# A change to a kernel

A Trainium2 kernel in raw Bass. Each change is traced through the code before it is run; then its result is given, and at the end why.

## The inputs

From the reference program:

~~~python
D_MODEL = 1024
BATCH = 1
SEQ = 512
DEPTH = 1
CHUNK = 64
Q_BLOCK = 128
TOKEN_BLOCK = 128
EPS = 1e-6
SB_HEADS = 8
SB_HEAD_DIM = 64
SB_WIDTH = SB_HEADS * SB_HEAD_DIM
MLA_HEADS = 8
MLA_NOPE_DIM = 64
MLA_ROPE_DIM = 32
MLA_QK_DIM = MLA_NOPE_DIM + MLA_ROPE_DIM
MLA_V_DIM = 64
MLA_Q_RANK = 384
MLA_KV_RANK = 256
MLA_WIDTH = MLA_HEADS * MLA_V_DIM
ROPE_THETA = 10000.0
MIX_WIDTH = SB_WIDTH + MLA_WIDTH
IN_SPLITS = (SB_WIDTH, 2 * SB_WIDTH, 3 * SB_WIDTH,
             3 * SB_WIDTH + MLA_Q_RANK,
             3 * SB_WIDTH + MLA_Q_RANK + MLA_KV_RANK)
IN_PROJ_WIDTH = 3 * SB_WIDTH + MLA_Q_RANK + MLA_KV_RANK + MLA_ROPE_DIM
PEER_HEADS = 8
PEER_N_KEYS = 128
PEER_N_EXPERTS = PEER_N_KEYS * PEER_N_KEYS
PEER_KEY_DIM = 256
PEER_HALF_DIM = PEER_KEY_DIM // 2
PEER_TOPK = 16
HEAD_DIM = 64
N_HEADS = D_MODEL // HEAD_DIM
ML_HEADS = N_HEADS // 4
FOX_HEADS = (N_HEADS - ML_HEADS) // 2
MOBA_HEADS = N_HEADS - ML_HEADS - FOX_HEADS
FOX_W = FOX_HEADS * HEAD_DIM
def setup_inputs(seed=0):
    out = dict(first_inputs(seed))
    for name, value in second_inputs(seed + 1).items():
        if name != "x":
            out[name + "_2"] = value
    return out
def setup_inputs(seed=0):
    import zlib
    import numpy as np
    out = dict(_drawn_inputs(seed))
    spreads = {}
    factors = {'attn_norm': 2.718,
     'cq_norm': 5.819,
     'ckv_norm': 3.772,
     'q_norm': 5.11,
     'k_norm': 5.144,
     'sb_out_norm': 5.322,
     'mla_out_norm': 5.332,
     'ffn_norm': 8.0,
     'peer_w_q': 5.248,
     'peer_sub_keys': 5.24,
     'peer_u': 5.77,
     'peer_v': 5.215,
     'b_ada_2': 7.261,
     'norm1_g_2': 8.0,
     'norm2_g_2': 22.819,
     'fox_f_bias_2': 25.389,
     'fox_q_g_2': 23.049,
     'fox_k_g_2': 25.532,
     'ml_conv_b_2': 64.0,
     'ml_i_bias_2': 64.0,
     'ml_f_bias_2': 43.493,
     'ml_h_g_2': 64.0,
     'moba_q_g_2': 24.601,
     'moba_k_g_2': 22.799,
     'ml_conv_w_2': 6.075}
    for name, (base, spread) in spreads.items():
        noise = np.random.default_rng([zlib.crc32(name.encode()), seed]).standard_normal(out[name].shape)
        drawn = base * np.exp(spread * noise) if base else spread * noise
        out[name] = __import__('jax').numpy.asarray(drawn.astype(out[name].dtype))
    for name, factor in factors.items():
        out[name] = (out[name] * factor).astype(out[name].dtype)
    return out
~~~

## The kernel

This version passes the check below. Parts that the changes do not touch are left out, as marked.

~~~python
from contextlib import ExitStack
import math
import numpy as np
import concourse.bass as bass
import concourse.mybir as mybir
F32 = mybir.dt.float32
F32R = mybir.dt.float32r
BF16 = mybir.dt.bfloat16
I32 = mybir.dt.int32
U32 = mybir.dt.uint32
ALU = mybir.AluOpType
ACT = mybir.ActivationFunctionType
AX = mybir.AxisListType.X
ds = bass.ds
P = 128
T = 512
TB = T // P
D = 1024
# ... lines 19 to 21 left out
SB_H, HD = 8, 64
SB_W = SB_H * HD
MLA_H, NOPE, ROPE, MLA_QK, MLA_V = 8, 64, 32, 96, 64
# ... lines 25 to 28 left out
PH, PK, PN, PD = 8, 16, 128, 128
ML_H, FOX_H, MOBA_H = 4, 6, 6
SM_H = FOX_H + MOBA_H
FOX_W, ML_W, MOBA_W = FOX_H * HD, ML_H * HD, MOBA_H * HD
# ... lines 33 to 43 left out
def program(nc, a, out):
    with ExitStack() as ctx:
        def sb(name, shape, dt=F32):
            return ctx.enter_context(nc.sbuf_tensor(name, shape, dt))
        def sb_twin(name, shape):
            offset = nc.sbuf_base
# ... lines 50 to 56 stand in the diff
        ident = sb("ident", [P, P])
# ... lines 58 to 68 left out
        GQ, GK = 2, 2 + SM_H
        gains = sb("gains", [P, GK + SM_H])
# ... lines 71 to 78 left out
        def view(start, *dims, of=None):
            n = math.prod(dims)
            assert start + n <= ARENA, (start, dims)
            ap = arena[:, start:start + n] if of is None else of[:, :]
            if len(dims) == 2:
                ap = ap.rearrange("p (a b) -> p a b", b=dims[1])
            if len(dims) == 3:
                ap = ap.rearrange("p (a b c) -> p a b c", b=dims[1], c=dims[2])
            return ap
# ... lines 88 to 122 left out
        def norm_T(tag, src, segments, dst, dstT, gain_cols=None, shift_cols=None, gain_row=None,
# ... lines 124 to 130 left out
            with nc.Block() as block:
# ... lines 132 to 140 left out
                def _(act):
# ... lines 142 to 152 left out
                    nc.scalar.activation(rstd[:, 0:ns, t], stat[:, 0:ns, t], ACT.Exp,
                                         scale=-0.5).then_inc(rstd_ready, 1)
# ... lines 155 to 210 left out
        def attention(tag, kind, heads, K, scratch, stage, q_gain, k_gain, v, dst, mask, kbias=None,
# ... lines 212 to 214 left out
            qT, kT = view(s0 + 768, 512), view(s0 + 1280, 512)
            probs = view(s0 + 1792, 2, 512)
            probsT = view(s0 + 2816, 2, 512)
# ... lines 218 to 220 left out
            q_ps, k_ps = psum[0], psum[1]
# ... lines 222 to 527 left out
        GT = 2 * P
        U_RING, V_RING, DIAG, Q_T, SC = 0, R * D, 2 * R * D, 2 * R * D + R * P, 2 * R * D + R * P + 2 * GT
        W_Q = SC + 2 * PH * 2 * PN
# ... lines 531 to 768 left out
        hT_flat = hT[:, :, :].rearrange("p k t -> p (k t)")
# ... lines 770 to 913 left out
        def after(engine, count, n):
            if n > 0:
                engine.wait_ge(count, n)
        (pads_zeroed, q_turned, k_turned, q_ready, k_ready, scored, logged, ready_for_exp, probs_ready, turned, turned_out,
         summed, stored) = attention_sems
        counts_from_zero(attention_sems)
# ... lines 920 to 931 stand in the diff
        peak, total, recip = sb("peak", [P, 2]), sb("total", [P, 2]), sb("recip", [P, 2])
        def unit_of(p, u):
            tb = 2 * p.group + u % 2
# ... lines 935 to 939 left out
        def head_due(p, slot, lead):
            at = slot + lead
            n = at // (2 * p.gap)
            return n + p.group * UNITS // 2 if at % (2 * p.gap) == 0 and 0 <= n < UNITS // 2 else None
        def head_bufs(p, head):
# ... lines 945 to 962 stand in the diff
            ins.then_inc(k_turned, 1)
        def copy_q(p, act, head):
            kind, h, n, qT, _ = head_bufs(p, head)
            K = MLA_QK if kind else HD
            act.wait_ge(pads_zeroed, p.group + 1)
            act.wait_ge(q_turned, head + 1)
            after(act, scored, 2 * (head - n) + 2)
            nc.scalar.activation(qT[0:K, :], p.q_ps[0:K, 0:GT], ACT.Copy,
                                 scale=gains[0:K, 0:1] if kind else float(HD) ** -0.5).then_inc(q_ready, 1)
        def copy_k(p, dve, head):
            kind, h, n, _, kT = head_bufs(p, head)
            K = MLA_QK if kind else HD
            dve.wait_ge(pads_zeroed, p.group + 1)
            dve.wait_ge(k_turned, head + 1)
# ... lines 977 to 982 left out
        def score(p, pe, u):
            kind, h, tb, n = unit_of(p, u)
            _, _, _, qT, kT = head_bufs(p, u // 2)
# ... lines 986 to 1005 left out
        def before_exp(p, dve, u):
# ... lines 1007 to 1021 left out
            nc.vector.tensor_tensor(p.work1[:, 0:n], s, p.work1[:, 0:n], ALU.subtract).then_inc(ready_for_exp, 1)
        def exponents(p, act, u):
            kind, h, tb, n = unit_of(p, u)
            act.wait_ge(ready_for_exp, u + 1)
            after(act, turned, u)
            if kind:
                after(act, stored, u - 1)
                nc.scalar.activation(p.probs[:, 0:n], p.s_ps[u % len(p.s_ps)][:, 0:n], ACT.Exp, bias=peak[:, u % 2:u % 2 + 1],
                                     accum_out=total[:, u % 2:u % 2 + 1]).then_inc(probs_ready, 1)
            else:
                nc.scalar.activation(p.probs[:, 0:n], p.work1[:, 0:n], ACT.Exp).then_inc(probs_ready, 1)
        def turn_probs(p, pe, u):
# ... lines 1034 to 1039 stand in the diff
        def copy_probs(p, engine, copy, u):
            kind, h, tb, n = unit_of(p, u)
            engine.wait_ge(turned, u + 1)
            after(engine, summed, u)
            copy(p.probsT[:, 0:n], p.t_ps[:, 0:n]).then_inc(turned_out, 1)
        def sum_values(p, pe, u):
# ... lines 1046 to 1052 stand in the diff
                ins = nc.tensor.matmul(p.o_ps, p.probsT[:, j * P:(j + 1) * P], v, start=(j == 0), stop=(j == tb))
            ins.then_inc(summed, 1)
        def store_out(p, dve, u):
            kind, h, tb, n = unit_of(p, u)
            dve.wait_ge(summed, u + 1)
            if kind:
# ... lines 1059 to 1061 left out
                nc.vector.tensor_scalar(rows[:, tb, SB_W + h * HD:SB_W + (h + 1) * HD], p.o_ps, r, None,
                                        ALU.mult).then_inc(stored, 1)
            else:
                nc.vector.tensor_copy(rows[:, tb, h * HD:(h + 1) * HD], p.o_ps).then_inc(stored, 1)
        hT_of = [hT_flat[:, g * KD * GT:(g + 1) * KD * GT].rearrange("p (k t) -> p k t", t=GT) for g in range(2)]
        att_a = att_places(0, 2, (0, 1, 2, 3, 4, 5, 6, 7),
                           [view(W_Q + i * GT, GT) for i in range(2)], [view(W_Q + 512 + i * GT, GT) for i in range(2)],
                           [view(W_Q + 1024 + i * GT, GT) for i in range(2)], [view(W_Q + 1536 + i * GT, GT) for i in range(2)],
# ... lines 1070 to 1076 stand in the diff
        A_SLOTS = range(-3, 2 * UNITS + 8)
        with nc.Block() as block:
# ... lines 1079 to 1086 left out
            def _(pe):
                for slot in A_SLOTS:
                    if (u := due(att_a, slot, 6)) is not None:
                        sum_values(att_a, pe, u)
                    if (u := due(att_a, slot, 4)) is not None:
                        turn_probs(att_a, pe, u)
# ... lines 1093 to 1099 stand in the diff
                for slot in A_SLOTS:
                    if (u := due(att_a, slot, 3)) is not None:
                        exponents(att_a, act, u)
                    if (u := due(att_a, slot, 1)) is not None:
# ... lines 1104 to 1118 left out
        w_q = view(W_Q, KD, 2 * PD)
        w_q_loaded, q_summed, q_copied = sem("w_q_loaded"), sem("q_summed"), sem("q_copied")
        sc_summed, sc_copied = sem("sc_summed"), sem("sc_copied")
# ... lines 1122 to 1194 left out
        q_T = view(Q_T, 2, GT)
        sc = view(SC, 2, PH, 2 * PN)
# ... lines 1197 to 1216 left out
        u_in = [sem(f"u_in{i}") for i in range(R)]
# ... lines 1218 to 1224 stand in the diff
        w_o_b_loaded = sem("w_o_b_loaded")
        B_TBS = range(2, 4)
        B0 = 4
        BE = B0 + att_b.gap * UNITS + 4
# ... lines 1229 to 1233 left out
        def dve_count(n):
# ... lines 1235 to 1270 stand in the diff
        X2, Y2 = PROJ_SB + 7680, PROJ_SB + 10752
        proj2_of = [view(PROJ_SB, 2, 3 * SM_W), view(12288, 2, 3 * SM_W)]
        mvo_of = [view(PROJ_SB + 4608, 2, 2 * ML_W), view(16896, 2, 2 * ML_W)]
        conv_k = view(PROJ_SB + 5632, 2, T)
# ... lines 1275 to 1280 left out
        late = hT_flat[:, 2048:4096]
# ... lines 1282 to 1300 left out
        TILES_2 = [(MV0, ML_W), (MO0, ML_W), (0, 384), (BQ0, 384), (384, 384), (BQ0 + 384, 384), (768, 384), (BQ0 + 768, 384),
# ... lines 1302 to 1313 left out
        w_2_loaded, in2_summed, in2_copied = [sem("w_2_even"), sem("w_2_odd")], sem("in2_summed"), sem("in2_copied")
# ... lines 1315 to 1318 left out
        g2_turned, cols_ready = sem("g2_turned"), sem("cols_ready")
# ... lines 1320 to 1325 left out
        def load_w_2(sync, t):
            if t == 8:
                sync.wait_ge(gates_zeroed, 1)
                for c0, n, at in ((FF0, FOX_H, 0), (MF0, ML_H, MF), (MI0, ML_H, NG + MF)):
                    sync.dma_start(w_g_a[:, :, at:at + n], w_in_2[:, :, c0:c0 + n]).then_inc(w_2_loaded[0], 16)
                sync.dma_start(w_mq_a, w_in_2[:, :, MQK0:MQK0 + ML_W]).then_inc(w_2_loaded[0], 16)
                return
            after(sync, in2_summed, t - 1)
            c0, n = TILES_2[t]
            sync.dma_start(tile_2(t), w_in_2[:, :, c0:c0 + n]).then_inc(w_2_loaded[t % 2], 16)
# ... lines 1336 to 1408 left out
        def gates_turn(pe, g, ps):
            r = slice(MF, MF + ML_H)
            pe.wait_ge(g2_floor, g + 1)
            for i, rows_of in enumerate((gate_of[g].top, gate_of[g].floor)):
                for b in range(2):
                    ins = nc.tensor.transpose(ps[:, (2 * i + b) * ML_H:(2 * i + b + 1) * ML_H],
                                              rows_of[r, (2 * g + b) * P:(2 * g + b + 1) * P], ident[r, r])
            ins.then_inc(g2_turned, 1)
        def gates_cols(dve, g, ps):
            dve.wait_ge(g2_turned, g + 1)
            nc.vector.tensor_copy(ml_cols.rearrange("p i b h -> p (i b h)"), ps[:, 0:4 * ML_H]).then_inc(cols_ready, 1)
# ... lines 1420 to 1422 left out
        def conv_sum(dve, g, j):
            src, o = conv_in_of[g], conv_out_of[g][:, j, :]
# ... lines 1425 to 1478 left out
        def o2_copy(act, g, k):
            act.wait_ge(y2_turned, KD * g + k + 1)
            nc.scalar.copy(hT_of[g][:, k, :], psum[4 + k % 4][:, 0:GT]).then_inc(y2_copied, 1)
# ... lines 1482 to 1487 left out
        def o2_add(dve, g, b, banks):
# ... lines 1489 to 1491 left out
            for half in range(2):
                c = slice(half * 512, (half + 1) * 512)
                nc.vector.tensor_tensor(rows[:, tb, c], banks[half][:, :], gate_row[:, c], ALU.mult)
            dve.drain()
# ... lines 1496 to 1503 stand in the diff
            p.U0, p.E0, p.H0, p.L0 = (2 + g) * UNITS, 2 * UNITS + 2 * SM_H * g, UNITS + SM_H * g, UNITS + 2 * ML_H * g
            return p
        def due2(p, slot, stage):
            at = slot - p.offsets[stage]
            return at // p.gap if at % p.gap == 0 and 0 <= at // p.gap < UNITS else None
        def head2_due(p, slot, lead):
            at = slot + lead
            return at // (2 * p.gap) if at % (2 * p.gap) == 0 and 0 <= at // (2 * p.gap) < SM_H else None
        def unit2(p, u):
            tb = 2 * p.g + u % 2
            return u // 2, tb, (tb + 1) * P, u // 2 >= SM_H
        def turn_head2(p, pe, h):
            if h == 0:
                pe.wait_ge(r2_scaled, 2 * p.g + 2)
            pe.wait_ge(q_ready, p.H0 + h)
            pe.wait_ge(k_ready, p.H0 + h)
            for b in range(2):
                ins = nc.tensor.transpose(p.q_ps[0:HD, b * P:(b + 1) * P], proj2_of[p.g][:, b, h * HD:(h + 1) * HD], ident[:, :])
            ins.then_inc(q_turned, 1)
            for tb in range(2 * p.g + 2):
                ins = nc.tensor.transpose(p.k_ps[0:HD, tb * P:(tb + 1) * P],
                                          proj2_of[tb // 2][:, tb % 2, SM_W + h * HD:SM_W + (h + 1) * HD], ident[:, :])
            ins.then_inc(k_turned, 1)
        def copy_q2(p, act, h):
            act.wait_ge(q_turned, p.H0 + h + 1)
# ... lines 1529 to 1539 stand in the diff
            t = slice(u % 2 * P, u % 2 * P + P)
            if u >= 2:
                if unit2(p, u - 2)[3]:
# ... lines 1543 to 1549 stand in the diff
                    pe.wait_ge(g2_done, p.g + 1)
                nc.tensor.matmul(s, conv_q_of[p.g][r, j, t], conv_k[r, j, 0:n], start=True, stop=True)
                o, m = p.decay_ps[u % 2][:, 0:n], MF + h - SM_H
                nc.tensor.matmul(o, ident[MF:MF + ML_H, m:m + 1].to_broadcast([ML_H, P]), gate_of[p.g].bias[MF:MF + ML_H, 0:n],
                                 start=True, stop=False)
            else:
                o = s
                pe.wait_ge(q_ready, p.H0 + h + 1)
                pe.wait_ge(k_ready, p.H0 + h + 1)
                if p.rows_in_k:
                    if h == 0:
                        pe.wait_ge(row_moved, 16 * SM_H)
# ... lines 1562 to 1599 left out
        def turn_probs2(p, pe, u):
            h, tb, n, ml = unit2(p, u)
            if ml:
                pe.wait_ge(ready_for_exp, p.U0 + u + 1)
            else:
                pe.wait_ge(probs_ready, p.E0 + u + 1)
            pe.wait_ge(turned_out, p.U0 + u)
# ... lines 1607 to 1609 left out
        def copy_probs2(p, engine, copy, u):
            h, tb, n, ml = unit2(p, u)
            engine.wait_ge(turned, p.U0 + u + 1)
            engine.wait_ge(summed, p.U0 + u)
            copy(p.probsT[:, 0:n], p.t_ps[:, 0:n]).then_inc(turned_out, 1)
        def sum_values2(p, pe, u):
# ... lines 1616 to 1625 stand in the diff
            r, t = recip2[:, u % 4:u % 4 + 1], total2[:, u % 4:u % 4 + 1]
            dve.wait_ge(summed, p.U0 + u + 1)
            if ml:
                nc.vector.scalar_tensor_tensor(out=r, in0=t, scalar=-1.0, in1=ml_cols[:, 1, u % 2, h - SM_H:h - SM_H + 1],
                                               op0=ALU.mult, op1=ALU.max)
                dve.drain()
                nc.vector.tensor_tensor(t, t, r, ALU.max)
# ... lines 1633 to 1642 stand in the diff
        U2 = I0 + 85
        Y0 = U2 + 3 * UNITS + 6
        O2_0 = Y0 + 10
# ... lines 1646 to 1651 stand in the diff
                if k == 0:
                    pe.wait_ge(b_normed, 8)
# ... lines 1654 to 1681 left out
                                           start=(kk == 0), stop=(kk == KD - 1))
# ... lines 1683 to 1703 stand in the diff
            if O2_0 <= slot < O2_0 + 2 * KD:
# ... lines 1705 to 1709 left out
        def block2_act(act, slot):
# ... lines 1711 to 1760 left out
            if (u := due2(att2_a, slot - U2, 3)) is not None:
                exponents2(att2_a, act, u)
            if (u := due2(att2_a, slot - U2, 1)) is not None:
# ... lines 1764 to 1769 stand in the diff
                gate_rms(act, 0)
            if Y0 + 1 <= slot < Y0 + 1 + KD:
                o2_copy(act, 0, slot - Y0 - 1)
        def block2_dve(dve, slot):
            if slot == 2:
                dve.wait_ge(b_squared, 8)
                nc.vector.tensor_scalar(stat[:, 0, 0:2], stat[:, 0, 0:2], 1.0 / D, EPS, ALU.mult, ALU.add).then_inc(b_mean, 1)
            if slot in (4, 5):
                b = slot - 4
                dve.wait_ge(b_rstd, 3)
                nc.vector.tensor_scalar(rows[:, b, :], x[:, b, :], rstd[:, 0, b:b + 1], None, ALU.mult).then_inc(b_normed, 1)
# ... lines 1781 to 1788 left out
            if slot == I0 + 7 * KD:
                dve.wait_ge(in2_summed, 7)
                nc.vector.memset(w_g_a, 0.0).then_inc(gates_zeroed, 1)
                dve.wait_ge(sc_copied, 2 * PH)
# ... lines 1793 to 1796 left out
                gates_add(dve, 0, psum[4])
# ... lines 1798 to 1804 stand in the diff
                conv_sum(dve, 0, slot - G0 - 8)
            if slot == G0 + 13:
                nc.vector.tensor_copy(conv_tail, conv_in_of[0][:, :, GT:])
            if (u := due2(att2_a, slot - U2, 7)) is not None:
# ... lines 1809 to 1816 stand in the diff
                gate_apply(dve, 0, ml_gain_a)
# ... lines 1818 to 1822 left out
        with nc.Block() as block:
            @block.sync
            def _(sync):
                for Q in range(1, PH + 1):
                    load_w_q(sync, Q)
                sync.wait_ge(stored, 2 * UNITS)
                for i, (k0, k1) in enumerate(((0, 6), (6, 8))):
                    sync.dma_start(w_o_b[i], w_o_all[:, k0:k1, :]).then_inc(w_o_b_loaded, 16)
                for Q in range(PH + 1, 2 * PH):
                    load_w_q(sync, Q)
                    if Q == PH + 2:
                        sync.wait_ge(o1_added, 4)
                        for name, col0, n, r0 in GATE_BIAS:
# ... lines 1836 to 1844 stand in the diff
                    load_w_out_a(sync, i)
            @block.gpsimd
            def _(pool):
# ... lines 1848 to 1854 left out
                for i in range(STEPS + 1):
                    for j in range(PK):
                        if i == 2 * PH + 5 and j == 0:
                            pool.wait_ge(q_copied, 2 * PH)
                            pool.wait_ge(sc_summed, 2 * PH)
# ... lines 1860 to 1875 left out
            def _(pe):
# ... lines 1877 to 1888 left out
                def in_background(slot):
                    if (u := due(att_b, slot, 6)) is not None:
                        sum_values(att_b, pe, u)
                    if (u := due(att_b, slot, 4)) is not None:
                        turn_probs(att_b, pe, u)
# ... lines 1894 to 1900 stand in the diff
                        n = slot - O1_0
# ... lines 1902 to 1909 left out
                            turn_h(k)
# ... lines 1911 to 1916 stand in the diff
                                                  ident[:, :])
                    ins.then_inc(b_turned, 1)
                def turn_h(k):
                    if k == 0:
                        pe.wait_ge(b_normed, 6)
# ... lines 1922 to 1927 left out
                for Q in range(3):
                    for c in range(2):
# ... lines 1930 to 1943 stand in the diff
            def _(act):
# ... lines 1945 to 1952 left out
                def spread(s, j):
# ... lines 1954 to 1958 left out
                    nc.scalar.activation(diag[:, m % R, :], ident[:, :], ACT.Copy,
                                         scale=coef[:, s % 2, j:j + 1]).then_inc(diag_ready, 1)
                def in_background(slot):
# ... lines 1962 to 1981 left out
                    if BE + 5 <= slot < BE + 5 + KD:
                        k = slot - BE - 5
                        act.wait_ge(b_turned, k + 1)
                        nc.scalar.activation(hT_of[1][:, k, :], psum[4 + k % 4][:, 0:GT], ACT.Copy,
                                             scale=col("sb_out_norm", k)).then_inc(b_copied, 1)
# ... lines 1987 to 1991 left out
                    if slot == N4_0 + 2:
# ... lines 1993 to 1995 left out
                        nc.scalar.activation(rstd[:, 0, 2:4], stat[:, 0, 2:4], ACT.Exp, scale=-0.5).then_inc(b_rstd, 1)
                    if N4_0 + 5 <= slot < N4_0 + 5 + KD // 2:
# ... lines 1998 to 2012 stand in the diff
                            if j not in DVE_J:
# ... lines 2014 to 2023 stand in the diff
            def _(dve):
# ... lines 2025 to 2075 left out
                    nc.vector.tensor_scalar(share[:, s % TB, :], best_exp, best_sum, None, ALU.mult).then_inc(chosen, 1)
                    dve.drain()
# ... lines 2078 to 2087 stand in the diff
                    after(dve, diag_ready, pe_count((s - 1) * PK))
                    nc.vector.tensor_tensor(coef[:, s % 2, :], gelu, share[:, s % TB, :], ALU.mult).then_inc(coef_ready, 1)
                def add_value(s, j):
# ... lines 2091 to 2093 left out
                    nc.vector.scalar_tensor_tensor(out=x[:, tb, :], in0=v_ring[:, n % R, :], scalar=coef[:, s % 2, j:j + 1],
                                                   in1=x[:, tb, :], op0=ALU.mult, op1=ALU.add).then_inc(v_taken, 1)
                def add(tb):
                    dve.wait_ge(v_used, pe_count((tb + 1) * PH * PK))
# ... lines 2098 to 2102 left out
                def in_background(slot):
                    if (u := due(att_b, slot, 7)) is not None:
# ... lines 2105 to 2111 stand in the diff
                        for s in range(2):
                            nc.vector.tensor_scalar(stat[:, s, 2:4], stat[:, s, 2:4], 1.0 / SB_W, EPS, ALU.mult,
                                                    ALU.add).then_inc(b_mean, 1)
                    if slot in (BE + 3, BE + 4):
                        tb = 2 + slot - BE - 3
                        dve.wait_ge(b_rstd, 1)
                        for s, c0 in enumerate((0, SB_W)):
                            o = rows[:, tb, c0:c0 + 512]
                            nc.vector.tensor_scalar(o, o, rstd[:, s, tb:tb + 1], None, ALU.mult).then_inc(b_normed, 1)
# ... lines 2121 to 2128 left out
                    if slot in (N4_0 + 3, N4_0 + 4):
                        tb = 2 + slot - N4_0 - 3
                        dve.wait_ge(b_rstd, 2)
                        nc.vector.scalar_tensor_tensor(out=rows[:, tb, :], in0=x[:, tb, :], scalar=rstd[:, 0, tb:tb + 1],
                                                       in1=ffn_gain[:, :], op0=ALU.mult, op1=ALU.mult).then_inc(b_normed, 1)
# ... lines 2134 to 2139 left out
                for i in range(STEPS + 1):
                    s = i + AHEAD
                    for j in range(PK):
# ... lines 2143 to 2146 left out
                        if i >= 1 and j == 0:
                            weigh(i - 1)
                        if i >= 1 and j in DVE_J:
                            add_value(i - 1, j)
                        if i >= PH + 1 and i % PH == 1 and j == 2:
                            add(i // PH - 1)
                        if s < STEPS:
                            if j in (0, 2):
                                choose_half(s, j // 2)
# ... lines 2156 to 2209 left out
        with nc.Block() as block:
# ... lines 2211 to 2269 left out
            def _(dve):
# ... lines 2271 to 2276 left out
                for i in range(S0):
# ... lines 2278 to 2290 left out
                    if i == 8:
# ... lines 2292 to 2300 stand in the diff
        with nc.Block() as block:
# ... lines 2302 to 2336 left out
            def _(dve):
                gates_cols(dve, 1, psum[3])
                for slot in B_SLOTS:
                    if (u := due2(att2_b, slot, 7)) is not None:
                        store_out2(att2_b, dve, u)
                    if (u := due2(att2_b, slot, 5)) is not None:
                        copy_probs2(att2_b, dve, nc.vector.tensor_copy, u)
# ... lines 2344 to 2350 stand in the diff
                def row_tile(k):
# ... lines 2352 to 2551 left out
~~~

## The check

Each version is built for the chip and then run in the instruction-level simulator with its race detector on. The run must end, and the outputs must be finite and agree with the reference within bounds. A version can fail by a data race, a semaphore race, a deadlock, NaN or inf, wrong values, a read of memory that it has not written, or a refusal by the build. The simulator fills memory that was never written with NaN and refuses most reads of bytes that still belong to an earlier tile.

## Change 1, to the kernel above

~~~diff
--- before.py
+++ after.py
@@ -50,7 +50,10 @@
             return sb(name, shape), nc.alloc_sbuf_tensor_at(name + "_r", shape, F32R, offset=offset)
         def sem(name):
             return ctx.enter_context(nc.semaphore(name))
-        psum = [ctx.enter_context(nc.psum_tensor(f"bank{i}", [P, 512], F32)) for i in range(8)]
+        psum = [ctx.enter_context(nc.psum_tensor(f"bank{i}", [P, 512], F32)) for i in range(2)]
+        h_ps = ctx.enter_context(nc.psum_tensor("h_ps", [P, D], F32))
+        psum += [h_ps[:, 0:512], h_ps[:, 512:1024]]
+        psum += [ctx.enter_context(nc.psum_tensor(f"bank{i}", [P, 512], F32)) for i in range(4, 8)]
         x = sb("x", [P, TB, D])
         rows, rows_r = sb_twin("rows", [P, TB, D])
         hT, hT_r = sb_twin("hT", [P, KD, T])
@@ -920,12 +923,12 @@
         UNITS = 4 * SB_H
         class Att:
             pass
-        def att_places(group, gap, offsets, sb_kT, mla_kT, sb_qT, mla_qT, s_ps, t_ps, o_ps, k_ps, q_ps, scratch, q_beside_o):
+        def att_places(group, gap, offsets, sb_kT, mla_kT, sb_qT, mla_qT, s_ps, t_ps, o_ps, k_ps, q_ps, scratch, shared):
             p = Att()
             p.group, p.gap, p.offsets = group, gap, offsets
             p.n_max = 2 * P * (group + 1)
             p.kT, p.qT = (sb_kT, mla_kT), (sb_qT, mla_qT)
-            p.q_beside_o = q_beside_o
+            p.shared = shared
             p.s_ps, p.t_ps, p.o_ps, p.k_ps, p.q_ps = s_ps, t_ps, o_ps, k_ps, q_ps
             p.work0, p.work1, p.probs, p.probsT = (scratch[:, i * p.n_max:(i + 1) * p.n_max] for i in range(4))
             return p
@@ -945,18 +948,23 @@
             kind, h = head // SB_H % 2, head % SB_H
             n = len(p.kT[kind])
             return kind, h, n, p.qT[kind][head % n], p.kT[kind][head % n]
-        def turn_head(p, pe, head):
+        def turn_q(p, pe, head):
             kind, h, _, _, _ = head_bufs(p, head)
             K = MLA_QK if kind else HD
-            if p.q_beside_o:
+            if p.shared:
                 after(pe, stored, 2 * head - 2)
             after(pe, q_ready, head)
-            after(pe, k_ready, head)
             for i in range(2):
                 tb = 2 * p.group + i
                 src = q_up[:, tb, h * K:(h + 1) * K] if kind else proj_sb[:, tb, h * K:(h + 1) * K]
                 ins = nc.tensor.transpose(p.q_ps[0:K, i * P:(i + 1) * P], src, ident[:, :])
             ins.then_inc(q_turned, 1)
+        def turn_k(p, pe, head):
+            kind, h, _, _, _ = head_bufs(p, head)
+            K = MLA_QK if kind else HD
+            after(pe, k_ready, head)
+            if p.shared:
+                after(pe, turned_out, 2 * head - 1)
             for tb in range(2 * p.group + 2):
                 src = k_full[:, tb, h * K:(h + 1) * K] if kind else proj_sb[:, tb, SB_W + h * K:SB_W + (h + 1) * K]
                 ins = nc.tensor.transpose(p.k_ps[0:K, tb * P:(tb + 1) * P], src, ident[:, :])
@@ -1034,6 +1042,8 @@
             kind, h, tb, n = unit_of(p, u)
             pe.wait_ge(probs_ready, u + 1)
             after(pe, turned_out, u)
+            if p.shared and (u + 1) // 2 + 1 <= UNITS:
+                pe.wait_ge(k_ready, (u + 1) // 2 + 1)
             for j in range(tb + 1):
                 ins = nc.tensor.transpose(p.t_ps[:, j * P:(j + 1) * P], p.probs[:, j * P:(j + 1) * P], ident[:, :])
             ins.then_inc(turned, 1)
@@ -1046,7 +1056,7 @@
             kind, h, tb, n = unit_of(p, u)
             pe.wait_ge(turned_out, u + 1)
             after(pe, stored, u)
-            if p.q_beside_o and u // 2 + 2 <= UNITS:
+            if p.shared and u // 2 + 2 <= UNITS:
                 pe.wait_ge(q_ready, u // 2 + 2)
             for j in range(tb + 1):
                 v = v_all[:, j, h * HD:(h + 1) * HD] if kind else proj_sb[:, j, 2 * SB_W + h * HD:2 * SB_W + (h + 1) * HD]
@@ -1070,7 +1080,7 @@
                            psum[0:2], psum[2], psum[3][:, 0:HD], psum[4], psum[5], hT_flat[:, 2048:4096], False)
         att_b = att_places(1, 4, (0, 1, 2, 3, 4, 5, 6, 7),
                            [view(Q_UP, 512)], [view(Q_UP + 512, 512)], [view(Q_UP + 1024, GT)], [view(Q_UP + 1280, GT)],
-                           psum[4:5], psum[5], psum[7][:, GT:GT + HD], psum[6], psum[7], hT_flat[:, 2048:4096], True)
+                           psum[4:5], psum[5], psum[7][:, GT:GT + HD], psum[5], psum[7], hT_flat[:, 2048:4096], True)
         w_o_all = a["w_o"][0].rearrange("(k p) n -> p k n", p=P)
         w_o_a = [view(SC, 4, D), view(0, 4, D)]
         w_o_loaded = sem("w_o_loaded")
@@ -1093,7 +1103,8 @@
                     if (u := due(att_a, slot, 0)) is not None:
                         score(att_a, pe, u)
                     if (head := head_due(att_a, slot, 3)) is not None:
-                        turn_head(att_a, pe, head)
+                        turn_q(att_a, pe, head)
+                        turn_k(att_a, pe, head)
             @block.scalar
             def _(act):
                 act.preload_act_table_set("natural_log_exp_and_others")
@@ -1218,7 +1229,7 @@
         v_in = [sem(f"v_in{i}") for i in range(R)]
         u_used, v_used, pre_ready, gelu_ready = sem("u_used"), sem("v_used"), sem("pre_ready"), sem("gelu_ready")
         coef_ready, diag_ready, y_added = sem("coef_ready"), sem("diag_ready"), sem("y_added")
-        v_taken = sem("v_taken")
+        v_taken, h_placed = sem("v_taken"), sem("h_placed")
         b_squared, b_mean, b_rstd, b_normed, b_turned, b_copied = norm_sems
         counts_from_zero(norm_sems)
         w_o_b = [view(PROJ_SB, 6, D), view(K_FULL, 2, D)]
@@ -1235,36 +1246,38 @@
             return n // PK * len(DVE_J) + sum(j < n % PK for j in DVE_J)
         def pe_count(n):
             return n - dve_count(n)
+        qs_ps = psum[6]
         def query_due(i):
             if i < PH - 3:
-                return i + 3
-            return i - 13 + PH if 0 <= i - 13 < PH else None
+                return [(i + 3, 1)]
+            if 12 <= i < 16:
+                return [(PH + 2 * (i - 12), 0), (PH + 2 * (i - 12) + 1, 8)]
+            return []
         def query(pe, Q, c):
             pe.wait_ge(w_q_loaded, 16 * Q + 16)
-            after(pe, q_copied, Q)
+            after(pe, sc_copied, Q)
             if Q == PH and c == 0:
                 pe.wait_ge(b_copied, 2 * KD)
             for k in range(KD):
-                ins = nc.tensor.matmul(psum[2][:, c * GT:(c + 1) * GT], w_q[:, k, c * PD:(c + 1) * PD],
+                ins = nc.tensor.matmul(qs_ps[:, c * GT:(c + 1) * GT], w_q[:, k, c * PD:(c + 1) * PD],
                                        hT_of[Q // PH][:, k, :], start=(k == 0), stop=(k == KD - 1))
             ins.then_inc(q_summed, 1)
         def copy_query(act, Q):
             act.wait_ge(q_summed, 2 * Q + 2)
             after(act, sc_summed, Q)
-            nc.scalar.copy(q_T.rearrange("p c t -> p (c t)"), psum[2][:, :]).then_inc(q_copied, 1)
+            nc.scalar.copy(q_T.rearrange("p c t -> p (c t)"), qs_ps[:, :]).then_inc(q_copied, 1)
         def half_scores(pe, Q):
             pe.wait_ge(q_copied, Q + 1)
-            after(pe, sc_copied, Q)
             for i in range(2):
                 for c in range(2):
-                    ins = nc.tensor.matmul(psum[3][:, (2 * i + c) * PN:(2 * i + c + 1) * PN], q_T[:, c, i * P:(i + 1) * P],
+                    ins = nc.tensor.matmul(qs_ps[:, (2 * i + c) * PN:(2 * i + c + 1) * PN], q_T[:, c, i * P:(i + 1) * P],
                                            keysT[:, Q % PH + c * PH, :], start=True, stop=True)
             ins.then_inc(sc_summed, 1)
         def copy_scores(act, Q):
             act.wait_ge(sc_summed, Q + 1)
             if Q >= PH:
                 act.wait_ge(chosen, Q + 1)
-            nc.scalar.copy(sc[:, :, Q % PH, :], psum[3][:, :].rearrange("p (i n) -> p i n", i=2)).then_inc(sc_copied, 1)
+            nc.scalar.copy(sc[:, :, Q % PH, :], qs_ps[:, :].rearrange("p (i n) -> p i n", i=2)).then_inc(sc_copied, 1)
         C0 = 17 * PK + 3
         SM_QK = 2 * SM_W
         NG = 36
@@ -1496,8 +1509,10 @@
             nc.vector.tensor_tensor(x[:, tb, :], x[:, tb, :], rows[:, tb, :], ALU.add).then_inc(o2_added, 1)
         class Att2:
             pass
-        def att2_places(g, gap, offsets, q_lead, s_ps, decay_ps, t_ps, o_ps, k_ps, q_ps, qT, kT, probs, probsT, work0, rows_in_k):
+        def att2_places(g, gap, offsets, q_lead, s_ps, decay_ps, t_ps, o_ps, k_ps, q_ps, qT, kT, probs, probsT, work0, rows_in_k,
+                        o_beside_s):
             p = Att2()
+            p.o_beside_s = o_beside_s
             p.g, p.gap, p.offsets, p.q_lead, p.n_max = g, gap, offsets, q_lead, GT * (g + 1)
             p.s_ps, p.decay_ps, p.t_ps, p.o_ps, p.k_ps, p.q_ps = s_ps, decay_ps, t_ps, o_ps, k_ps, q_ps
             p.qT, p.kT, p.probs, p.probsT, p.work0, p.rows_in_k = qT, kT, probs, probsT, work0, rows_in_k
@@ -1529,11 +1544,14 @@
             act.wait_ge(scored, p.U0 + 2 * (h - len(p.qT)) + 2 if h >= len(p.qT) else p.U0)
             nc.scalar.activation(p.qT[h % len(p.qT)][0:HD, :], p.q_ps[0:HD, 0:GT], ACT.Copy,
                                  scale=gains[0:HD, GQ + h:GQ + h + 1]).then_inc(q_ready, 1)
-        def copy_k2(p, dve, h):
-            dve.wait_ge(k_turned, p.H0 + h + 1)
-            dve.wait_ge(scored, p.U0 + 2 * (h - len(p.kT)) + 2 if h >= len(p.kT) else p.U0)
-            nc.vector.tensor_scalar(p.kT[h % len(p.kT)][0:HD, :], p.k_ps[0:HD, 0:p.n_max], gains[0:HD, GK + h:GK + h + 1], None,
-                                    ALU.mult).then_inc(k_ready, 1)
+        def copy_k2(p, engine, scaled, h):
+            engine.wait_ge(k_turned, p.H0 + h + 1)
+            engine.wait_ge(scored, p.U0 + 2 * (h - len(p.kT)) + 2 if h >= len(p.kT) else p.U0)
+            scaled(p.kT[h % len(p.kT)][0:HD, :], p.k_ps[0:HD, 0:p.n_max], gains[0:HD, GK + h:GK + h + 1]).then_inc(k_ready, 1)
+        def scaled_dve(out, src, gain):
+            return nc.vector.tensor_scalar(out, src, gain, None, ALU.mult)
+        def scaled_act(out, src, gain):
+            return nc.scalar.activation(out, src, ACT.Copy, scale=gain)
         def score2(p, pe, u):
             h, tb, n, ml = unit2(p, u)
             s = p.s_ps[u % 2][:, 0:n]
@@ -1543,7 +1561,11 @@
                     pe.wait_ge(ready_for_exp, p.U0 + u - 1)
                 else:
                     pe.wait_ge(probs_ready, p.E0 + u - 1)
+            if p.o_beside_s and u >= 3:
+                pe.wait_ge(stored, p.U0 + u - 2)
             if ml:
+                if p.o_beside_s and u > 2 * SM_H:
+                    pe.wait_ge(logged, p.L0 + u - 2 * SM_H)
                 j, r = (h - SM_H) // 2, slice((h - SM_H) % 2 * HD, (h - SM_H) % 2 * HD + HD)
                 if h == SM_H:
                     pe.wait_ge(conv_ready, p.g + 1)
@@ -1616,10 +1638,15 @@
             h, tb, n, ml = unit2(p, u)
             pe.wait_ge(turned_out, p.U0 + u + 1)
             pe.wait_ge(stored, p.U0 + u)
+            if p.o_beside_s and u + 1 < UNITS:
+                if unit2(p, u + 1)[3]:
+                    pe.wait_ge(ready_for_exp, p.U0 + u + 2)
+                else:
+                    pe.wait_ge(probs_ready, p.E0 + u + 2)
             for j in range(tb + 1):
                 v = (mvo_of[j // 2][:, j % 2, (h - SM_H) * HD:(h - SM_H + 1) * HD] if ml else
                      proj2_of[j // 2][:, j % 2, SM_QK + h * HD:SM_QK + (h + 1) * HD])
-                ins = nc.tensor.matmul(p.o_ps, p.probsT[:, j * P:(j + 1) * P], v, start=(j == 0), stop=(j == tb))
+                ins = nc.tensor.matmul(p.o_ps[u % 2], p.probsT[:, j * P:(j + 1) * P], v, start=(j == 0), stop=(j == tb))
             ins.then_inc(summed, 1)
         def store_out2(p, dve, u):
             h, tb, n, ml = unit2(p, u)
@@ -1633,10 +1660,11 @@
                 dve.drain()
             nc.vector.reciprocal(r, t)
             dve.drain()
-            nc.vector.tensor_scalar(rows[:, tb, h * HD:(h + 1) * HD], p.o_ps, r, None, ALU.mult).then_inc(stored, 1)
-        att2_a = att2_places(0, 3, (0, 1, 2, 3, 4, 5, 6, 7), 2, [psum[4], psum[2]], [psum[4][:, GT:], psum[2][:, GT:]], psum[5],
-                             psum[3][:, 0:HD], psum[6], psum[7], [late[:, 1024:1280]], [late[:, 1280:1536]],
-                             [late[:, 256:512], late[:, 512:768]], late[:, 768:1024], late[:, 0:256], False)
+            nc.vector.tensor_scalar(rows[:, tb, h * HD:(h + 1) * HD], p.o_ps[u % 2], r, None, ALU.mult).then_inc(stored, 1)
+        att2_a = att2_places(0, 3, (0, 1, 2, 3, 4, 5, 7, 8), 2, psum[4:6], [psum[7]] * 2, psum[6],
+                             [psum[5][:, GT:GT + HD], psum[4][:, GT:GT + HD]], psum[7][:, GT:], psum[7],
+                             [late[:, 1024:1280]], [late[:, 1280:1536]],
+                             [late[:, 256:512], late[:, 512:768]], late[:, 768:1024], late[:, 0:256], False, True)
         I0 = 15
         G0 = I0 + 72
         R0 = I0 + 49
@@ -1646,6 +1674,7 @@
         def block2_pe(pe, slot):
             if slot == 1:
                 pe.wait_ge(b_copied, 2 * KD)
+                pe.wait_ge(sc_copied, 2 * PH)
                 gate_rows(pe, G1)
             if 6 <= slot < 6 + KD:
                 k = slot - 6
@@ -1683,21 +1712,18 @@
             if 0 <= t < 10 and k == KD - 1:
                 ins.then_inc(in2_summed, 1)
             if slot == G0 + 4:
-                pe.wait_ge(sc_copied, 2 * PH)
-                gates_turn(pe, 0, psum[3])
+                pe.wait_ge(in2_copied, 8)
+                gates_turn(pe, 0, psum[7])
             if (u := due2(att2_a, slot - U2, 6)) is not None:
-                if u == 0:
-                    pe.wait_ge(cols_ready, 1)
                 sum_values2(att2_a, pe, u)
             if (u := due2(att2_a, slot - U2, 4)) is not None:
                 turn_probs2(att2_a, pe, u)
             if (u := due2(att2_a, slot - U2, 0)) is not None:
-                if u == 1:
-                    pe.wait_ge(q_copied, 2 * PH)
                 score2(att2_a, pe, u)
             if (h := head2_due(att2_a, slot - U2, 4)) is not None:
                 if h == 0:
                     pe.wait_ge(in2_copied, 10)
+                    pe.wait_ge(cols_ready, 1)
                 turn_head2(att2_a, pe, h)
             if Y0 <= slot < Y0 + KD:
                 o2_turn(pe, 0, slot - Y0)
@@ -1764,6 +1790,7 @@
                 exp_decay2(att2_a, act, u)
             if (h := head2_due(att2_a, slot - U2, 2)) is not None:
                 copy_q2(att2_a, act, h)
+                copy_k2(att2_a, act, scaled_act, h)
             if slot == Y0:
                 gate_square(act, 0)
             if slot == Y0 + 2:
@@ -1798,7 +1825,7 @@
             if slot == G0 + 2:
                 gates_sum(dve, 0)
             if slot == G0 + 5:
-                gates_cols(dve, 0, psum[3])
+                gates_cols(dve, 0, psum[7])
             if slot in (G0 + 3, G0 + 4):
                 conv_sum(dve, 0, slot - G0 - 3)
             if slot in (G0 + 10, G0 + 11):
@@ -1809,8 +1836,6 @@
                 store_out2(att2_a, dve, u)
             if (u := due2(att2_a, slot - U2, 2)) is not None:
                 before_exp2(att2_a, dve, u)
-            if (h := head2_due(att2_a, slot - U2, 2)) is not None:
-                copy_k2(att2_a, dve, h)
             if slot == Y0 + 1:
                 gate_reduce(dve, 0)
             if slot == Y0 + 3:
@@ -1836,9 +1861,7 @@
                             sync.dma_start(gate_bias[r0:r0 + n, col0:col0 + 1], a[name].rearrange("o n -> n o")).then_inc(bias_loaded, 16)
                         for t in range(2):
                             load_w_2(sync, t)
-                    if Q == 2 * PH - 2:
-                        load_w_2(sync, 2)
-                for t in range(3, len(TILES_2)):
+                for t in range(2, len(TILES_2)):
                     load_w_2(sync, t)
                 sync.dma_start(ml_gain_a, a["ml_h_g_2"].to_broadcast([P, ML_W])).then_inc(ml_gain_loaded, 16)
                 for i in range(3):
@@ -1894,7 +1917,9 @@
                     if (u := due(att_b, slot, 0)) is not None:
                         score(att_b, pe, u)
                     if (head := head_due(att_b, slot, 4)) is not None:
-                        turn_head(att_b, pe, head)
+                        turn_q(att_b, pe, head)
+                    if (head := head_due(att_b, slot, 2)) is not None:
+                        turn_k(att_b, pe, head)
                     if BE + 5 <= slot < BE + 5 + KD:
                         turn_mixed(slot - BE - 5)
                     if O1_0 <= slot < O1_0 + 2 * KD:
@@ -1911,6 +1936,7 @@
                 def turn_mixed(k):
                     if k == 0:
                         pe.wait_ge(b_normed, 4)
+                        pe.wait_ge(sc_copied, PH)
                     after(pe, b_copied, k - 3)
                     for i, tb in enumerate(B_TBS):
                         ins = nc.tensor.transpose(psum[4 + k % 4][:, i * P:(i + 1) * P], rows[:, tb, k * P:(k + 1) * P],
@@ -1930,14 +1956,14 @@
                         query(pe, Q, c)
                     half_scores(pe, Q)
                 for i in range(STEPS + 1):
-                    Q = query_due(i)
                     for j in range(PK):
                         if i >= 1 and j not in DVE_J:
                             values(i - 1, j)
-                        if Q is not None and j in (1, 4):
-                            query(pe, Q, j // 4)
-                        if Q is not None and j == 7:
-                            half_scores(pe, Q)
+                        for Q, j0 in query_due(i):
+                            if j in (j0, j0 + 3):
+                                query(pe, Q, (j - j0) // 3)
+                            if j == j0 + 5:
+                                half_scores(pe, Q)
                         in_background(i * PK + j - B0)
                         block2_pe(pe, i * PK + j - C0)
             @block.scalar
@@ -1998,15 +2024,25 @@
                         for k in range(2 * (slot - N4_0 - 5), 2 * (slot - N4_0 - 5) + 2):
                             act.wait_ge(b_turned, KD + k + 1)
                             nc.scalar.copy(hT_of[1][:, k, :], psum[4 + k % 4][:, 0:GT]).then_inc(b_copied, 1)
+                def place_h(tb):
+                    after(act, u_used, tb * PH * PK)
+                    if tb >= 2:
+                        act.wait_ge(b_normed, tb + 4)
+                    for half in range(2):
+                        c = slice(half * 512, (half + 1) * 512)
+                        ins = nc.scalar.copy(h_ps[:, c], rows[:, tb, c])
+                    ins.then_inc(h_placed, 1)
                 act.preload_act_table_set("natural_log_exp_and_others")
+                place_h(0)
                 for Q in range(3):
                     copy_query(act, Q)
                     copy_scores(act, Q)
                     if Q < AHEAD:
                         share_exp(Q)
                 for i in range(STEPS + 1):
-                    Q = query_due(i)
                     for j in range(PK):
+                        if i % PH == 0 and j == 0 and 1 <= i // PH < TB:
+                            place_h(i // PH)
                         if i >= 1:
                             if j == 0:
                                 gelus(i - 1)
@@ -2014,10 +2050,11 @@
                                 spread(i - 1, j)
                         if i + AHEAD < STEPS and j == 5:
                             share_exp(i + AHEAD)
-                        if Q is not None and j == 5:
-                            copy_query(act, Q)
-                        if Q is not None and j == 8:
-                            copy_scores(act, Q)
+                        for Q, j0 in query_due(i):
+                            if j == j0 + 4:
+                                copy_query(act, Q)
+                            if j == j0 + 6:
+                                copy_scores(act, Q)
                         in_background(i * PK + j - B0)
                         block2_act(act, i * PK + j - C0)
             @block.vector
@@ -2078,10 +2115,10 @@
                 def dot(s, j):
                     n, tb = s * PK + j, s // PH
                     dve.wait_ge(u_in[n % R], 16 * (n // R) + 16)
-                    if tb == 2 and s % PH == 0 and j == 0:
-                        dve.wait_ge(b_normed, 6)
+                    if s % PH == 0 and j == 0:
+                        dve.wait_ge(h_placed, tb + 1)
                     nc.vector.scalar_tensor_tensor(out=u_ring[:, n % R, :], in0=u_ring[:, n % R, :], scalar=1.0,
-                                                   in1=rows[:, tb, :], op0=ALU.mult, op1=ALU.mult,
+                                                   in1=h_ps[:, :], op0=ALU.mult, op1=ALU.mult,
                                                    accum_out=pre[:, s % 2, j:j + 1]).then_inc(u_used, 1)
                 def weigh(s):
                     dve.wait_ge(gelu_ready, s + 1)
@@ -2105,7 +2142,7 @@
                         store_out(att_b, dve, u)
                     if (u := due(att_b, slot, 2)) is not None:
                         before_exp(att_b, dve, u)
-                    if (head := head_due(att_b, slot, 3)) is not None:
+                    if (head := head_due(att_b, slot, 1)) is not None:
                         copy_k(att_b, dve, head)
                     if slot == BE + 2:
                         dve.wait_ge(b_squared, 4)
@@ -2292,9 +2329,9 @@
                         rms_reduce(dve, 1, 1)
                 for b in range(2):
                     rms_scale(dve, 1, b)
-        att2_b = att2_places(1, 2, (0, 1, 2, 3, 4, 5, 6, 7), 2, psum[0:2], psum[6:8], psum[2], psum[3][:, 0:HD], psum[4], psum[5],
+        att2_b = att2_places(1, 2, (0, 1, 2, 3, 4, 5, 6, 7), 2, psum[0:2], psum[6:8], psum[2], [psum[3][:, 0:HD]] * 2, psum[4], psum[5],
                              [qT_b[:, i, :] for i in range(2)], [kT_b[:, h, :] for h in range(SM_H)],
-                             [view(6144 + i * T, T) for i in range(2)], view(6144 + 2 * T, T), view(6144 + 3 * T, T), True)
+                             [view(6144 + i * T, T) for i in range(2)], view(6144 + 2 * T, T), view(6144 + 3 * T, T), True, False)
         w_out_b = [view(X2, 6, D), view(9216, 2, D)]
         ml_gain_b = view(9216 + 2 * D, ML_W)
         B_SLOTS = range(-4, 2 * UNITS + 8)
@@ -2344,7 +2381,7 @@
                     if (u := due2(att2_b, slot, 2)) is not None:
                         before_exp2(att2_b, dve, u)
                     if (h := head2_due(att2_b, slot, 2)) is not None:
-                        copy_k2(att2_b, dve, h)
+                        copy_k2(att2_b, dve, scaled_dve, h)
         with nc.Block() as block:
             @block.tensor
             def _(pe):
~~~

### Trace

1. The diff in order.
 - PSUM: banks 2 and 3 become one tensor `h_ps` [P, 1024]; `psum[2]` and `psum[3]` become its halves.
 - `q_beside_o` becomes `shared`. `turn_head` splits into `turn_q` and `turn_k`, with new waits in `turn_k`, `turn_probs` and `sum_values`. `att_b.k_ps` moves from bank 6 to bank 5.
 - Query sums and scores share bank 6, with a new schedule in `query_due`.
 - `att2_a`: s in banks 4/5, o in the opposite bank from column 256, t in bank 6, decay, q and k in bank 7. `copy_k2` moves from DVE to ACT. Stages 6 and 7 move to offsets 7 and 8. New waits accompany `o_beside_s`.
 - `gates_turn` and `gates_cols` use bank 7; tile 2 of the w_2 loads comes later.
 - `place_h` copies rows into `h_ps`; `dot` reads it.
 - `att2_b` keeps its banks in the new argument form.

2. `h_ps`: 1024 fp32 are 4096 bytes, two banks, so the total stays at eight. `dot` has in0 in SBUF and in1 in PSUM. The Trainium skill's PSUM page permits one PSUM tensor input per VectorE instruction, and its advanced page allows reading several banks. GpSimd does not appear here. Legal.

3. `place_h`: is the old row still being read? For tb=1, ACT at i=8 waits `u_used` 128, all dots of s=0..7. `dot` at s=8 waits `h_placed` 2. For tb=2 the wait is `b_normed` 6, that is 4 from BE+3 and BE+4, plus 2 from N4_0+3 and N4_0+4. For tb=3 the wait is 7, reached by block-2 slot 4 at iteration 279, long before 384. Rows 0 and 1 are rewritten at iteration 279, after DVE has seen `h_placed` 2. The increment is on the second ACT copy, and the Trainium skill's PSUM page gives ACT a strict FIFO queue. No cycle appears: DVE's step i-1 needs only earlier ACT steps.

4. Bank 6, one query. `query(Q)` waits `sc_copied` Q; `copy_query` waits `q_summed` 2Q+2; `half_scores` waits `q_copied` Q+1; `copy_scores` waits `sc_summed` Q+1. Q=3 at i=0 runs at j=1, 4, then ACT 5, PE 6, ACT 7. Q=8 and 9 at i=12 run at 0, 3, 4, 5, 6 and 8, 11, 12, 13, 14. Q=15 ends at i=15, j=14. `chosen` Q+1 is produced at about i=Q-AHEAD, earlier. `turn_mixed` now waits `sc_copied` 8, and `query` of Q=8 waits `b_copied` 16. Block 2 waits `sc_copied` 16 at slot 1. Each neighbour is closed. N4_0 is not printed, so whether PE's `turn_h` precedes iteration 192 cannot be shown; it is not counted as a fault.

5. `att_b` bank 5, shared by k and t. With 8 slots per head, `turn_k(h)` at 8h-2 waits `turned_out` 2h-1, so units through 2h-2 have left. `turn_probs(2h-1)` at 8h waits `k_ready` h+1, met by DVE's `copy_k` at 8h-1. First head 16: `k_ready` 16 and `turned_out` 31 come from `att_a`. Last u=63: (64)//2+1=33 exceeds 32, so no impossible wait. Bank 7 keeps the stored and `q_ready` waits. Closed.

6. `att2_a` s beside o. o(u-3) lies in the bank of s(u). `score2(u)` at 3u waits `stored` u-2; `sum_values2(u-3)` was at 3u-2 and its store at 3u-1. For u=3 that is stored 1, unit 0. `sum_values2(v)` at 3v+7 waits for unit v+1's exponent (at 3v+6) or `ready_for_exp`. The last unit, v=31, skips it. Decay in bank 7: u=25 waits `logged` L0+1, the read of unit 24. These close.

7. `gates_turn` in bank 7 waits `in2_copied` 8; the bank mapping of the tiles is unprinted. `turn_head2` of head 0 waits `cols_ready` and `in2_copied` 10. That covers the DVE read before q arrives.

8. `att2_a` q and k now both live in bank 7: q columns 0 to 255, k columns 256 to 511. The unchanged `turn_head2` does the two q transposes, `ins.then_inc(q_turned, 1)`, then two more transposes into `p.k_ps`, then `k_turned`. `copy_q2` waits `q_turned, p.H0 + h + 1` and a `scored` value, never `k_turned`. Can ACT read bank 7 while PE writes k?
 - Head h≥1: `scored` must reach U0+2h. `score2(2h-1)` is issued at slot 6h-3, after `turn_head2(h)` at 6h-4. TensorE matmuls complete in order by the Trainium skill, so the k transposes have finished. For h=1: score at 3, turn at 2. Closed, by way of the single qT buffer.
 - Head 0: the wait is `p.U0` = 64, already reached by the first attentions. What remains is `q_turned` H0+1, incremented before the k transposes. PE goes straight on to write columns 256 to 511 of bank 7, partitions 0 to 63, while ACT reads columns 0 to 255 of the same partitions.

9. Does anything else order head 0? `copy_k2` waits `k_turned` but comes after `copy_q2` on ACT. `in2_copied` and `cols_ready` hold PE before the q transposes, not ACT after them. `r2_scaled`, `q_ready` and `k_ready` are likewise PE-side waits ahead of both groups. Before the change, k was in bank 6 and q in bank 7, so the early `q_turned` was harmless. The Trainium skill's PSUM page says a TensorE write and a ScalarE read on one bank and quadrant collide even at disjoint columns.

10. Weighing: the other bank sharings carry explicit waits. Head 0 of `att2_a` leaves ACT's q read and PE's k transposes unordered in bank 7, quadrants 0 and 1. The forecast is a PSUM bank conflict reported as a data race; the remaining doubt is whether ACT's arrival overlaps the short transposes, should the detector go by time.

Verdict before the run: it fails with a data race (chance of passing: 36 in 100).

### Result

The version failed with a data race.

~~~text
PsumBankConflict: PSUM bank conflict (core 0): Activation READ(bank7) and the earlier PE WRITE(bank7) both use PSUM bank 7, partitions 0-31, and nothing orders them: the earlier instruction is PE instruction #2535 and engine Activation is only synchronized with PE instructions through #2533.
Prior Instruction I-9913 :  PE Matmult out=[dt.float32@bank7_set+384:[[512, 64], [1, 128]]] in=[dt.float32@ident_set:[[128, 128], [1, 128]], dt.float32@arena_set+26572:[[38000, 128], [1, 64]]] start_tensor_calc=True stop_tensor_calc=True is_transpose=True tile_size=(128, 64) tile_position=(0, 0)  update:S[att_k_turned]++1
Current Instruction I-12291 : ACT Activation wait:S[att_scores]>=64 out=[dt.float32@hT_set+3072:[[4096, 64], [1, 256]]] in=[dt.float32@bank7_set:[[512, 64], [1, 256]], 0, dt.float32@gains_set+2:[[26, 64], [1, 1]], 0] func=ActivationFunctionType.Copy  update:S[att_q_ready]++1
~~~

## Trying a fix

Step 8 found it: I-12291 is `copy_q2` of head 0, whose `att_scores` wait for 64 already holds; I-9913, PE #2535, is the last k transpose, beyond ACT's known #2533. A `k_turned` wait ahead of the q read would serve.

~~~diff
--- before.py
+++ after.py
@@ -1542,4 +1542,5 @@
         def copy_q2(p, act, h):
             act.wait_ge(q_turned, p.H0 + h + 1)
+            act.wait_ge(k_turned, p.H0 + h + 1)
             act.wait_ge(scored, p.U0 + 2 * (h - len(p.qT)) + 2 if h >= len(p.qT) else p.U0)
             nc.scalar.activation(p.qT[h % len(p.qT)][0:HD, :], p.q_ps[0:HD, 0:GT], ACT.Copy,
~~~

`k_turned` rises on the last k transpose, so ACT reads bank 7 only after both groups. `turn_head2` has no wait between the groups, so no cycle arises, in `att2_b` either, and the next head still waits for `q_ready` and `k_ready`. The remaining risk lies later, where the first run never came: o beside s in banks 4 and 5, decay in bank 7, and stores one slot later. Their printed waits close on paper, but some readers are not printed. Chance of passing: 79 in 100.

The patched version deadlocked.

~~~text
DeadlockException: Deadlock detected!
simulate(): machine quiescent with 6 timeline(s) still parked — deadlock:
  Core 0: DVE waits for PE, PE waits for DVE.
  The program has branches, so an instruction said to be still to come may never run.
  Core 0: DVE is stuck at I-15975 (Reciprocal, kernel.py:1662): att_summed (Sem117) is 70 and must be >= 71. PE I-10141 (Matmult, kernel.py:1650) would add 1, but comes 4 instructions after I-10135, where PE is stuck; 57 more instructions would add to it.
  Core 0: PE is stuck at I-10135 (EventSemaphore, just before kernel.py:1909): y_added (Sem180) is 2 and must be >= 3. DVE I-15989 (TensorTensor, kernel.py:2139) would add 1, but comes 10 instructions after I-15975, where DVE is stuck; 1 more instruction would add to it.
[cut]
~~~

### A second try, on top of the first

The first fault is gone; a deadlock that it hid now shows. I-15975 is the reciprocal in `store_out2`: 71 is `U0` 64 plus 7, so unit 6. With `U2` 100 its sum falls at slot 125 and its store at 126. `C0` is 275, so these are i=25, j=0 and j=1. PE stops at I-10135 for `y_added` 3, likely in the left-out `values(24, 0)`, ahead of that sum. DVE gives the count in `add(2)`, at i=25, j=2, behind the store. The change moved offsets 6, 7 to 7, 8; before, the sum came at slot 124, ahead of PE's wait. A repair must keep every sum and its store from straddling that point. Starting `U2` one slot later does so for the whole pipeline and leaves the spacing that step 6 relies on; reverting the offsets would not.

~~~diff
--- before.py
+++ after.py
@@ -1670,5 +1670,5 @@
         G0 = I0 + 72
         R0 = I0 + 49
-        U2 = I0 + 85
+        U2 = I0 + 86
         Y0 = U2 + 3 * UNITS + 6
         O2_0 = Y0 + 10
~~~

With `U2` 101, unit 5 is summed at slot 123 and stored at 124; unit 6 is summed at 126 and stored at 127, which is j=2, where `add(2)` stands earlier in the loop body. No `att2_a` work of DVE falls at 125 or 126. `Y0` and `O2_0` follow; the last transposes end at slot 229 of 252. Left-out code tied to fixed slots, and bank sharing in units not yet run, remain the risks. Chance of passing: 77 in 100.

The patched version passed the check.

The check confirms that both faults are gone; on a chip the patched version was not run. The `k_turned` wait also reaches `att2_b`, whose q and k banks differ, so that overlap of q copy and k transposes is given up needlessly. "must keep every sum and its store from straddling that point" is false: such a pair is harmless if the sum precedes PE's wait or the store follows `add(2)`. "the last transposes end at slot 229" is false: the transposes of `o2_turn` end at slot 210, and the range that starts at `O2_0` ends at 228. The wait inside `values` and the place of the call of `block2_dve` in DVE's loop stand in left-out lines, so the second try infers both; that `add(2)` comes ahead of unit 6's store at j=2 rests on the latter.

## Why change 1 failed

By the Trainium skill's PSUM page, a TensorE write and a ScalarE read may not use one bank and quadrant at once, even at disjoint columns. Before the change k sat in `psum[6]`, which protected head 0. The wait for `k_turned` covers all four transposes, since TensorE matmuls complete in order. A chip could be harmed too: the page measures this pairing as `PSUM_COLLISION` with mostly wrong reads. Whether these short accesses would overlap is not run.

The second rule is that each engine runs its stream in order. A DVE store placed ahead of the `add` for which PE waits may need only sums that PE issues before that wait. With the old offsets, unit 6's sum came before it; the new ones put it behind. Starting the pipeline a slot later puts unit 6's store behind the `add`, so the cycle is gone and no wait is dropped.

The trace in hindsight. The forecast was right for the first fault, and by the real cause; step 8 decided it, and step 9 ruled out other ordering. The deadlock went unforeseen: step 6 closes the waits between units, but nowhere is the later store weighed against `y_added`.

Two statements are false. Step 1 counts a new wait in `sum_values`; its `q_ready` wait was already there under `p.q_beside_o`, and only the flag's name changes to `p.shared`. Step 3: "Rows 0 and 1 are rewritten at iteration 279". `C0` is 275, so DVE's rewrite of row 0 falls at flat step 279 (slot 4) and of row 1 at 280 (slot 5).

Among the points that rested on unprinted lines are step 3's lack of a cycle (`AHEAD` and the place of the `dot` calls), step 4's `N4_0` and step 7's tile-to-bank mapping. The patched version keeps those arrangements, so the check accepts them. The first message also settles step 10's doubt: it objects that "nothing orders them", while the order of accesses it reports has PE's write earlier.

To carry over. When a change moves two buffers into one PSUM bank, check that each access by another engine is ordered, before or after, against every TensorE write to the same bank and quadrant, not just against the write to its own columns. Test the first trip separately, since a buffer-reuse wait that orders later trips may already be met there. When a stage moves to a later slot, replay both engines' program order around the waits of the other work that shares the loop.
